# A change to a kernel

A Trainium2 kernel in raw Bass. Each change is traced through the code before it is run; then its result is given, and at the end why.

## The inputs

From the reference program:

~~~python
D_MODEL = 1024
BATCH = 1
SEQ = 512
DEPTH = 2
CHUNK = 64
HEAD_DIM = 64
ROPE_THETA = 10000.0
EPS = 1e-6
NEG = -1e30
SWA_WINDOW = 128
SWA_CHUNKS = SWA_WINDOW // CHUNK
SWA_Q_HEADS = 8
SWA_KV_HEADS = 2
SWA_GROUP = SWA_Q_HEADS // SWA_KV_HEADS
SWA_WIDTH = SWA_Q_HEADS * HEAD_DIM
SWA_KV_WIDTH = SWA_KV_HEADS * HEAD_DIM
SSM_WIDTH = 256
SSM_GROUP_CH = 16
SSM_GROUPS = SSM_WIDTH // SSM_GROUP_CH
SSM_STATE = 64
SSM_DT_MIN = 1e-3
SSM_DT_MAX = 1e-1
FOX_HEADS = 4
FOX_WIDTH = FOX_HEADS * HEAD_DIM
FOX_BLOCK = 128
MIX_WIDTH = SWA_WIDTH + SSM_WIDTH + FOX_WIDTH
D_FF = 2816
IN_SIZES = (SWA_WIDTH, SWA_KV_WIDTH, SWA_KV_WIDTH, SSM_WIDTH, FOX_WIDTH, FOX_WIDTH, FOX_WIDTH, FOX_HEADS)
IN_WIDTH = sum(IN_SIZES)
IN_SPLITS = tuple(int(s) for s in np.cumsum(IN_SIZES)[:-1])
MIX_SPLITS = (SWA_WIDTH, SWA_WIDTH + SSM_WIDTH)
kernel_name = "hymba_swa_s5_fox_macaron_trunk"
~~~

The reference program's inputs, by name, type and shape:

~~~text
x: float32 [1, 512, 1024]
norm_gains: float32 [2, 6, 1024]
ffn1_gate: float32 [2, 1024, 2816]
ffn1_up: float32 [2, 1024, 2816]
ffn1_down: float32 [2, 2816, 1024]
w_in: float32 [2, 1024, 1796]
swa_sinks: float32 [2, 8]
ssm_lambda_re: float32 [2, 16, 64]
ssm_lambda_im: float32 [2, 16, 64]
ssm_log_dt: float32 [2, 16]
ssm_b_re: float32 [2, 16, 64, 16]
ssm_b_im: float32 [2, 16, 64, 16]
ssm_c_re: float32 [2, 16, 16, 64]
ssm_c_im: float32 [2, 16, 16, 64]
ssm_d: float32 [2, 256]
ssm_glu_w: float32 [2, 256, 256]
ssm_glu_b: float32 [2, 256]
fox_f_bias: float32 [2, 4]
mix_norm_gain: float32 [2, 1024]
w_out: float32 [2, 1024, 1024]
ffn2_gate: float32 [2, 1024, 2816]
ffn2_up: float32 [2, 1024, 2816]
ffn2_down: float32 [2, 2816, 1024]
~~~

## The kernel

This version passes the check below. Parts that the changes do not touch are left out, as marked.

~~~python
from contextlib import ExitStack
import numpy as np
import concourse.bass as bass
from concourse import mybir
F32 = mybir.dt.float32
F32R = mybir.dt.float32r
BF16 = mybir.dt.bfloat16
I32 = mybir.dt.int32
ALU = mybir.AluOpType
ACT = mybir.ActivationFunctionType
AX = mybir.AxisListType
P = 128
SEQ = 512
D_MODEL = 1024
DEPTH = 2
N_MLOAD = 3
D_FF = 2816
KD = D_MODEL // P
KF = D_FF // P
KH = KF // 2
TOK = SEQ // P
HD = 64
SWA_HEADS, FOX_HEADS = 8, 4
SWA_PAIRS, FOX_PAIRS = SWA_HEADS // 2, FOX_HEADS // 2
QA0, KA0, VA0, US0, QC0, KC0, VC0, FC0, IN_W = 0, 512, 640, 768, 1024, 1280, 1536, 1792, 1796
STATES = 64
ST = 16 * STATES // P
EPS = 1e-6
NEG = -1e30
SCALE = HD ** -0.5
TRAIL = 3
LAG_N, LAG_T, LAG_PV = 2, 3, 4
PROBS = 3
GELU_C = float(np.sqrt(2.0 / np.pi))
RAW_SLOTS, SPLIT_SLOTS = 4, 2
N_GU, N_DOWN, N_IN, N_OUT = 2 * KF, 2 * KD, 16, KD
U_GU1 = 0
U_DOWN1 = U_GU1 + N_GU
U_IN = U_DOWN1 + N_DOWN
U_OUT = U_IN + N_IN
U_GU2 = U_OUT + N_OUT
U_DOWN2 = U_GU2 + N_GU
U_LAYER = U_DOWN2 + N_DOWN
assert all(u % RAW_SLOTS == 0 for u in (U_DOWN1, U_IN, U_OUT, U_GU2, U_DOWN2, U_LAYER))
COLS = [("us0", US0), ("us1", US0 + P), ("fc", IN_W - P), ("ka", KA0), ("va", VA0),
        ("qa0", QA0), ("qa1", QA0 + P), ("qa2", QA0 + 2 * P), ("qa3", QA0 + 3 * P),
        ("kc0", KC0), ("vc0", VC0), ("qc0", QC0), ("kc1", KC0 + P), ("vc1", VC0 + P), ("qc1", QC0 + P)]
TILE = {name: m for m, (name, _) in enumerate(COLS)}
N_COLS = len(COLS)
N_AHEAD = TILE["kc0"]
PER_BANK = ((N_AHEAD + 1) // 2, N_COLS - (N_AHEAD + 1) // 2)
CUM0 = 96
ITEMS = [("swa", j, None, i, list(range(max(0, i - 1), i + 1))) for j in range(SWA_PAIRS) for i in range(TOK)]
ITEMS += [("fox", h // 2, h, i, list(range(i + 1))) for h in range(FOX_HEADS) for i in range(TOK)]
N_ITEMS = len(ITEMS)
N_PAIRS = SWA_PAIRS + FOX_PAIRS
def units_of(m):
    return (m, 1) if m < TILE["fc"] else (m, 2) if m == TILE["fc"] else (m + 1, 1)
def bank_of(m):
    return (m % 2, m // 2) if m < N_AHEAD else (1, N_AHEAD // 2 + m - N_AHEAD)
def last_item(pr):
    return (pr + 1) * TOK if pr < SWA_PAIRS else SWA_PAIRS * TOK + (pr - SWA_PAIRS + 1) * 2 * TOK
K_ID, K_CAUSAL, K_SWA, K_CMASK, K_COS, K_SIN = 0, 128, 256, 512, 640, 1152
K_ALL = 1664
R_GAIN, R_MIX, R_DSKIP, R_GLUB = 0, 96, 112, 116
R_A = 120
R_LRE, R_LIM, R_LDT = 0, 16, 32
R_B = 48
# ... lines 69 to 84 left out
def build(nc, x, norm_gains, ffn1_gate, ffn1_up, ffn1_down, w_in, swa_sinks, lam_re, lam_im, log_dt,
          b_re, b_im, c_re, c_im, d_skip, glu_w, glu_b, fox_f_bias, mix_gain, w_out,
          ffn2_gate, ffn2_up, ffn2_down, const, out):
    tables = nc.dram_tensor("ssm_tables", (DEPTH * ST, P, 2, SEQ), F32, kind="Internal").ap()
    with ExitStack() as ctx:
        def sb(name, shape, dt=F32):
            return ctx.enter_context(nc.sbuf_tensor(name, shape, dt))
        def sem(name):
            return ctx.enter_context(nc.semaphore(name))
        hT = sb("hT", [P, KD, SEQ])
        xl = sb("xl", [P, KD, SEQ], F32R)
        with ExitStack() as alias:
            yF = alias.enter_context(nc.sbuf_tensor("yF", [P, KD, SEQ], F32))
# ... lines 98 to 123 left out
        with ExitStack() as inside:
            Hh = inside.enter_context(nc.sbuf_tensor("Hh", [P, KF, SEQ], F32R))
            Hl = inside.enter_context(nc.sbuf_tensor("Hl", [P, KF, SEQ], F32R))
# ... lines 127 to 129 left out
        with ExitStack() as alias:
            yM = alias.enter_context(nc.sbuf_tensor("yM", [P, KD, SEQ], F32))
# ... lines 132 to 152 left out
        ps = [ctx.enter_context(nc.psum_tensor(f"ps{b}", [P, SEQ], F32)) for b in range(8)]
        PROJ, S_BANK, PT_BANK, PV_BANK, Y_BANK = (0, 1), (2, 3), 4, 0, 5
        BU_BANK, POST_BANK, PRE_BANK = (6, 7), 6, 7
        DOWN, OUT = (4, 5), (2, 3)
        GLU_BANK = (5, 7)
        BRANCH = ((6, 0, 3, 4 * P), (5, 4, 5, 2 * P), (7, 6, 7, 2 * P))
# ... lines 159 to 241 left out
        def view2(t):
            return t.rearrange("p a b -> p (a b)")
        PRE = {"ffn1": (0, 0, 0), "mixer": (1, 1, 2), "ffn2": (2, 3, 4)}
# ... lines 245 to 260 left out
            def load(n, slot, dst, src):
                sp.wait_ge(w_split, n + 1)
                sp.sem_inc(sp_gate, 1)
                sp.dma_start(dst, src).then_inc(landed[slot], 16)
            def columns(w, l, c0):
                return w[bass.ds(l, 1), :, c0].rearrange("a (k p) f -> p (a k) f", p=P)
            def ffn_loads(l, base_gu, base_down, gate, up, down):
                with sp.Fori(0, KF // 2) as j:
                    for i in range(4):
                        load(l * U_LAYER + j * 4 + base_gu + i, i, raw[:, i, 0:KD, :],
                             columns((gate, up)[i % 2], l, bass.ds(j * (2 * P) + (i // 2) * P, P)))
                with sp.Fori(0, KD // 2) as j:
                    for i in range(4):
                        rows = slice((i % 2) * KH * P, (i % 2 + 1) * KH * P)
                        load(l * U_LAYER + j * 4 + base_down + i, i, raw[:, i, :, :],
                             down[bass.ds(l, 1), rows, bass.ds(j * (2 * P) + (i // 2) * P, P)]
                             .rearrange("a (k p) f -> p (a k) f", p=P))
# ... lines 278 to 298 left out
        def _(pe):
# ... lines 300 to 313 left out
            def three(bank, slot, kw, kx, first, last):
                pe.matmul(bank, wh[:, slot, kw, :], xh[:, kx, :], start=first, stop=False)
                pe.matmul(bank, wh[:, slot, kw, :], xl[:, kx, :], start=False, stop=False)
                return pe.matmul(bank, wl[:, slot, kw, :], xh[:, kx, :], start=False, stop=last)
            def unit_x(n, slot, bank, k0=0, nk=KD):
                pe.wait_ge(w_split, n + RAW_SLOTS + 1)
                for k in range(nk):
                    mm = three(bank, slot, k, k0 + k, k0 + k == 0, k0 + k == KD - 1)
                mm.then_inc(unit_done, 1)
            def first_two(n, banks, xn, ks, sums=None):
                def one(i, k):
                    if k == 0:
                        pe.wait_ge(w_split, n + i + RAW_SLOTS + 1)
                    mm = three(ps[banks[i]][:, :], i, k, k, k == 0, k == KD - 1)
                    if k == KD - 1:
                        mm.then_inc(unit_done, 1)
# ... lines 330 to 341 left out
            def pre_sums(pn):
                def one(d):
                    pe.wait_ge(psq, pn * KD + d + 1)
                    pe.matmul(ps[PRE_BANK][:, :], ones[:, :], sq[:, d % 2, :],
                              start=(d == 0), stop=(d == KD - 1)).then_inc(pre_mm, 1)
                return one
            def post_norm(dn):
                pe.wait_ge(y_used, dn + KD + 2)
                pe.matmul(ps[POST_BANK][:, :], ones[:, :], acc[:, :], start=True, stop=True).then_inc(post_sum, 1)
            def ffn(l, base_gu, base_down, f_ffn, which, d_base):
                _, xi, _ = PRE[which]
                def pair(j, i0):
                    for i in range(i0, 4):
                        if i % 2 == 0:
                            pe.wait_ge(gu_free, l * (2 * KF) + j * 2 + f_ffn * KF + i // 2 + 1)
                        unit_x(l * U_LAYER + j * 4 + base_gu + i, i % 2, ps[i][:, :])
# ... lines 358 to 381 left out
            def mixer(l):
                base = l * U_LAYER + U_IN
                def project(m):
                    b, turn_ = bank_of(m)
                    pe.wait_ge(proj_free[b], l * PER_BANK[b] + turn_ + 1)
                    u0, nu = units_of(m)
                    for h in range(nu):
                        unit_x(base + u0 + h, (u0 + h) % 2, ps[PROJ[b]][:, :], h * (KD // nu), KD // nu)
                def project_half(m, half):
                    b, turn_ = bank_of(m)
                    u = units_of(m)[0]
                    if half == 0:
                        pe.wait_ge(proj_free[b], l * PER_BANK[b] + turn_ + 1)
                        pe.wait_ge(w_split, base + u + RAW_SLOTS + 1)
                    for k in range(half * (KD // 2), (half + 1) * (KD // 2)):
                        mm = three(ps[PROJ[b]][:, :], u % 2, k, k, k == 0, k == KD - 1)
                    if half:
                        mm.then_inc(unit_done, 1)
# ... lines 400 to 412 left out
                def values(v):
                    pe.wait_ge(vt_rdy, l * 3 + v + 1)
                    if v:
                        pe.wait_ge(pt_rdy, l * N_ITEMS + VALUES_AT[v] - LAG_T + 1)
                    for t in range(TOK):
                        mm = pe.transpose(ps[PT_BANK][:, t * P:(t + 1) * P], vT[:, t * P:(t + 1) * P], ident[:, :])
                    mm.then_inc(vt_mm, 1)
                def ssm_in(t):
                    pe.wait_ge(bu_free, l * ST + t + 1)
                    if t == 0:
                        pe.wait_ge(bt_rdy, l * 2 + 2)
                        pe.wait_ge(us_rdy, l * 2 + 2)
                    q = 32 * (t % 4)
                    for ri in range(2):
                        mm = pe.matmul(ps[BU_BANK[ri]][:, :], bT[q:q + 32, ri, t // 4, :], us[q:q + 32, t // 4, :],
                                       start=True, stop=True)
                    mm.then_inc(bu_mm, 1)
                def ssm_out(t):
                    pe.wait_ge(hs_rdy, l * ST + t + 1)
                    q = 32 * (t % 4)
                    bank = ps[Y_BANK]
                    if t == 4:
                        pe.wait_ge(y0_rdy, l * 2 + 1)
                    for ri in range(2):
                        mm = pe.matmul(bank[q:q + 32, :], cT[:, ri, t // 4, q:q + 32], hst[:, ri, :],
                                       start=(ri == 0), stop=(ri == 1), skip_group_check=True)
                    mm.then_inc(sy_mm, 1)
# ... lines 440 to 501 left out
                def branch_sum(d):
                    pe.wait_ge(psq, (l * 4 + 2) * KD + d + 1)
                    bank, first, last, _ = [b for b in BRANCH if b[1] <= d <= b[2]][0]
                    if d == 0:
                        pe.wait_ge(bu_free, l * ST + ST + 1)
                    if d == 4:
                        pe.wait_ge(gl_lg, l * 2 + 1)
                    pe.matmul(ps[bank][:, :], ones[:, :], sq[:, d % 2, :], start=(d == first),
                              stop=(d == last)).then_inc(pre_mm, 1)
                def glu():
                    pe.wait_ge(gl_v, l * 4 + 2)
                    for m in range(2):
                        for k in range(2):
                            mm = pe.matmul(ps[GLU_BANK[m]][:, :], gluw[:, k, m * P:(m + 1) * P], us[:, k, :],
                                           start=(k == 0), stop=(k == 1))
                        mm.then_inc(gl_mm, 1)
# ... lines 518 to 521 left out
                for m in range(2, N_AHEAD):
                    project(m)
                    if m in SSM_IN_AHEAD:
                        ssm_in(SSM_IN_AHEAD[m])
                    if m in SSM_OUT_AHEAD:
                        ssm_out(SSM_OUT_AHEAD[m])
                    if m == TILE["va"] + 2:
                        values(0)
                for s in range(N_ITEMS + LAG_PV):
                    if s in SSM_OUT_AT:
                        ssm_out(SSM_OUT_AT[s])
                    if s in SSM_IN_AT:
                        ssm_in(SSM_IN_AT[s])
                    if s < N_ITEMS:
                        scores(s)
# ... lines 537 to 555 left out
                def out_four(j, i0):
                    for i in range(i0, 4):
                        pe.wait_ge(y_used, l * (3 * KD) + KD + j * 4 + i + 1)
                        unit_x(l * U_LAYER + j * 4 + U_OUT + i, i % 2, ps[OUT[i % 2]][:, :])
# ... lines 560 to 590 left out
            def split(n, q, slot4, slot2, nk):
                act.wait_ge(landed[slot4], q * 16 + 16)
                act.wait_ge(unit_done, n + 1)
                act.activation(wh[:, slot2, 0:nk, :], raw[:, slot4, 0:nk, :], ACT.Copy).then_inc(w_hi, 1)
            def split_first(l, base, i, nk=KD):
                split(l * U_LAYER + base + i, l * (U_LAYER // 4) + base // 4, i, i, nk)
            def root(total, width, r, lns, ln_count, done):
                act.activation(r, total, ACT.Ln, bias=eps_t[:, :], scale=1.0 / width).then_inc(lns, 1)
                act.wait_ge(lns, ln_count)
                act.activation(r, r, ACT.Exp, scale=-0.5).then_inc(done, 1)
            def post_norm(l, q, next_base=None):
                if next_base is not None:
                    split_first(l, next_base, 0)
                act.wait_ge(post_sum, l * 3 + q + 1)
                root(ps[POST_BANK][:, :], D_MODEL, rstd[:, :], ln_rdy, l * 6 + 2 * q + 2, post_r)
                if next_base is not None:
                    split_first(l, next_base, 1)
# ... lines 608 to 620 left out
            def square_out(dn, last_unit, bank):
                act.wait_ge(unit_done, last_unit + SPLIT_SLOTS + 1)
                act.wait_ge(y_used, dn + 1)
                act.activation(sq[:, bank % 2, :], ps[bank][:, :], ACT.Square).then_inc(sq_rdy, 1)
            def ffn(l, base_gu, base_down, f_ffn, d_base):
                def sigmoid(fn):
                    g, e = sig[:, 0, :], sig[:, 1, :]
                    act.wait_ge(si_v, fn * 4 + 1)
                    act.activation(e, g, ACT.Abs).then_inc(si_a, 1)
                    act.wait_ge(si_a, fn * 4 + 1)
                    act.activation(e, e, ACT.Exp, scale=-1.0).then_inc(si_a, 1)
                    act.wait_ge(si_a, fn * 4 + 2)
                    act.activation(e, e, ACT.Ln, bias=ones[:, 0:1]).then_inc(si_a, 1)
                    act.wait_ge(si_v, fn * 4 + 2)
                    act.activation(e, e, ACT.Exp).then_inc(si_a, 1)
                def high(fn, b, f_slice):
                    act.wait_ge(h_full, fn + 1)
                    act.activation(Hh[:, f_slice, :], full[:, b:b + 1, :], ACT.Copy).then_inc(h_hi, 1)
                def pair(j, i0):
                    for i in range(i0, 4):
                        if i0 == 0 or i == 3:
                            split(l * U_LAYER + j * 4 + base_gu + i, l * (U_LAYER // 4) + j + base_gu // 4, i, i % 2, KD)
                        f = j * 2 + i // 2 - 1
                        fn = l * (2 * KF) + f_ffn * KF + f
                        if i % 2 == 0:
                            sigmoid(fn)
                        else:
                            high(fn, 1 - i // 2, bass.ds(f, 1))
# ... lines 649 to 652 left out
                def down_pair(j, peeled):
                    for i in range(4):
                        n = l * U_LAYER + j * 4 + base_down + i
                        split(n, l * (U_LAYER // 4) + j + base_down // 4, i, i % 2, KH)
                        if peeled and i == 0:
                            sigmoid(fn)
                            high(fn, 1, bass.ds(KF - 1, 1))
                        if i % 2 == 1 and not (peeled and i == 1):
                            square_out(l * (3 * KD) + d_base + j * 2 + i // 2 - 1, n - 2, DOWN[1 - i // 2])
# ... lines 662 to 667 left out
                def matrices():
                    act.wait_ge(bt_mm, l * 2 + 1)
                    act.activation(bT[:, :, :, :].rearrange("p a b c -> p (a b c)"), ps[2][:, :], ACT.Copy).then_inc(bt_rdy, 1)
                    act.wait_ge(bt_mm, l * 2 + 2)
                    act.activation(view2(cT[:, 0, :, :]), ps[3][:, 0:2 * P], ACT.Copy).then_inc(act_c, 1)
                    act.activation(view2(cT[:, 1, :, :]), ps[3][:, 2 * P:4 * P], ACT.Copy, scale=-1.0).then_inc(bt_rdy, 1)
                def swap(m, r):
                    act.wait_ge(unit_done, base + units_of(m)[0] + SPLIT_SLOTS + 1)
                    if r:
                        act.wait_ge(qk_rdy, l * (1 + SWA_PAIRS) + r)
                    for q in range(4):
                        o = 32 * (q ^ 1)
                        act.activation(sig[o:o + 32, 1, :], ps[PROJ[bank_of(m)[0]]][32 * q:32 * q + 32, :],
                                       ACT.Copy).then_inc(swp if q == 3 else act_c, 1)
                def values(v):
                    act.wait_ge(vt_mm, l * 3 + v + 1)
                    dst = va[:, :, :] if v == 0 else vc[:, v - 1, :, :]
                    act.activation(view2(dst), ps[PT_BANK][:, :], ACT.Copy).then_inc(v_rdy, 1)
                def forget():
                    r = slice(CUM0, P)
                    act.wait_ge(f_abs, l + 1)
                    act.activation(full[r, 0, :], full[r, 0, :], ACT.Exp, scale=-1.0).then_inc(f_e, 1)
                    act.wait_ge(f_e, l + 1)
                    act.activation(full[r, 0, :], full[r, 0, :], ACT.Ln, bias=ones[r, 0:1]).then_inc(f_ln, 1)
                def split_unit(u):
                    split(base + u, l * (U_LAYER // 4) + (U_IN + u) // 4, u % 4, u % 2,
                          KD // 2 if units_of(TILE["fc"])[0] in (u, u - 1) else KD)
# ... lines 695 to 728 left out
                def turned(n):
                    kind, j, h, i, keys = ITEMS[n]
                    g = l * N_ITEMS + n
                    act.wait_ge(pt_mm, g + 1)
                    if n >= 2:
                        act.wait_ge(pv_mm, g - 1)
                    w = len(keys) * P * (2 if kind == "swa" else 1)
                    act.activation(probT[:, n % 2, 0:w], ps[PT_BANK][:, 0:w], ACT.Copy).then_inc(pt_rdy, 1)
                def pair_out(pr):
                    act.wait_ge(pv_mm, l * N_ITEMS + last_item(pr))
                    dst = qa[:, pr, :] if pr < SWA_PAIRS else qf[:, 2 * (pr - SWA_PAIRS), :]
                    act.activation(dst, ps[PV_BANK][:, :], ACT.Copy).then_inc(o_free, 1)
# ... lines 741 to 753 left out
                def sigmoid_of(z, c, done):
                    act.activation(z, z, ACT.Exp, scale=-c).then_inc(gl_a, 1)
                    act.wait_ge(gl_a, done + 1)
                    act.activation(z, z, ACT.Ln, bias=ones[:, 0:1]).then_inc(gl_a, 1)
                    act.wait_ge(gl_a, done + 2)
                    act.activation(z, z, ACT.Exp, scale=-1.0).then_inc(gl_a, 1)
                def branch_root(b):
                    bank, _, last, width = BRANCH[b]
                    act.wait_ge(pre_mm, (l * 4 + 2) * KD + last + 1)
                    if b == 0:
                        act.wait_ge(sy_mm, l * ST + ST)
                    root(ps[bank][:, :], width, branch_r[b], br_ln, l * 3 + b + 1, br_r)
                def x_high(d):
                    act.wait_ge(x_full, l * KD + d + 1)
                    act.activation(xh[:, d, :], full[:, d % 2, :], ACT.Copy).then_inc(x_hi, 1)
# ... lines 769 to 802 left out
                def out_four(j, i0):
                    for i in range(i0, 4):
                        n = l * U_LAYER + j * 4 + U_OUT + i
                        split(n, l * (U_LAYER // 4) + j + U_OUT // 4, i, i % 2, KD)
                        square_out(l * (3 * KD) + KD + j * 4 + i - 2, n - 2, OUT[i % 2])
# ... lines 808 to 832 left out
        def _(dve):
            V = nc.vector
            steps = [0]
            def link(ins):
                steps[0] += 1
                ins.then_inc(dve_c, 1)
                dve.wait_ge(dve_c, steps[0])
# ... lines 840 to 856 left out
            def s(i):
                return ssm[:, i, :]
            def tt(o, a, b, op):
                link(V.tensor_tensor(s(o), s(a), s(b), op))
# ... lines 861 to 877 left out
            PI = float(np.nextafter(np.float32(np.pi), np.float32(0)))
# ... lines 879 to 900 left out
            def low(n, slot4, slot2, nk):
                dve.wait_ge(w_hi, n + 1)
                V.tensor_tensor(wl[:, slot2, 0:nk, :], raw[:, slot4, 0:nk, :],
                                wh[:, slot2, 0:nk, :].bitcast(F32), ALU.subtract).then_inc(w_split, 1)
            def low_first(l, base, i):
                low(l * U_LAYER + base + i, i, i, KD)
            def x_low(l, which, d):
                _, xi, g = PRE[which]
                dve.wait_ge(x_hi, (l * 4 + xi) * KD + d + 1)
                V.scalar_tensor_tensor(xl[:, d, :], hT[:, d, :], prm[:, bass.ds(l * 48 + g * KD + d, 1)],
                                       xh[:, d, :].bitcast(F32), ALU.mult, ALU.subtract).then_inc(x_rdy, 1)
            def out_tile(l, dn, y, d, half, bank, which, first):
                dve.wait_ge(sq_rdy, dn + 1)
                V.tensor_scalar(y, ps[bank][:, :], prm[:, bass.ds(l * 48 + which * KD + d, 1)], half,
                                ALU.mult, ALU.mult).then_inc(yv, 1)
                if first:
                    V.tensor_copy(acc[:, :], sq[:, bank % 2, :]).then_inc(y_used, 1)
                else:
                    dve.wait_ge(y_used, dn + 2)
                    V.tensor_tensor(acc[:, :], acc[:, :], sq[:, bank % 2, :], ALU.add).then_inc(y_used, 1)
# ... lines 921 to 937 left out
                def silu(fn, b, between):
                    g, e = sig[:, 0, :], sig[:, 1, :]
                    V.tensor_tensor(g, ps[2 * b][:, :], rstd[:, :], ALU.mult).then_inc(si_v, 1)
                    between()
                    dve.wait_ge(si_a, fn * 4 + 3)
                    V.scalar_tensor_tensor(e, g, 0.0, e, ALU.min, ALU.subtract).then_inc(si_v, 1)
                    dve.wait_ge(si_a, fn * 4 + 4)
                    V.tensor_tensor(e, g, e, ALU.mult).then_inc(si_v, 1)
                    dve.wait_ge(si_v, fn * 4 + 3)
                    V.tensor_tensor(e, e, rstd[:, :], ALU.mult).then_inc(si_v, 1)
                def times_up(fn, b, n_up):
                    dve.wait_ge(unit_done, n_up + SPLIT_SLOTS + 1)
                    dve.wait_ge(si_v, fn * 4 + 4)
                    V.tensor_tensor(full[:, b, :], ps[2 * b + 1][:, :], sig[:, 1, :], ALU.mult).then_inc(h_full, 1)
                    dve.wait_ge(h_full, fn + 1)
                    dve.sem_inc(gu_free, 1)
                def low_h(fn, b, f_slice):
                    dve.wait_ge(h_hi, fn + 1)
                    V.tensor_tensor(Hl[:, f_slice, :], full[:, b:b + 1, :], Hh[:, f_slice, :].bitcast(F32),
                                    ALU.subtract).then_inc(h_lo, 1)
# ... lines 958 to 973 left out
                pair(0, 2, True)
                with dve.Fori(1, KF // 2) as j:
                    pair(j, 0)
                fn = l * (2 * KF) + f_ffn * KF + KF - 1
                def down_pair(j, peeled):
                    for i in range(4):
                        n = l * U_LAYER + j * 4 + base_down + i
                        low(n, i, i % 2, KH)
                        if peeled and i == 0:
                            dve.wait_ge(unit_done, l * U_LAYER + base_gu + N_GU - 2 + SPLIT_SLOTS + 1)
                            silu(fn, 1, lambda: low_h(fn - 1, 0, bass.ds(KF - 2, 1)))
                            times_up(fn, 1, l * U_LAYER + base_gu + N_GU - 1)
                            low_h(fn, 1, bass.ds(KF - 1, 1))
                        if i % 2 == 1 and not (peeled and i == 1):
                            d = j * 2 + i // 2 - 1
                            out_tile(l, l * (3 * KD) + d_base + d,
                                     yF[:, bass.ds(d, 1), :].rearrange("p a n -> p (a n)"), d, 0.5,
                                     DOWN[1 - i // 2], post_gain, peeled)
                down_pair(0, True)
                with dve.Fori(1, KD // 2) as j:
                    down_pair(j, False)
                out_tile(l, l * (3 * KD) + d_base + KD - 1, yF[:, KD - 1, :], KD - 1, 0.5, DOWN[1], post_gain, False)
            def mixer(l):
                base = l * U_LAYER + U_IN
                mstep = [0]
                def mlink(ins):
                    mstep[0] += 1
                    ins.then_inc(dve_c, 1)
                    dve.wait_ge(dve_c, l * M_STEPS + setup + mstep[0])
                def complete(m):
                    u0, nu = units_of(m)
                    dve.wait_ge(unit_done, base + u0 + nu - 1 + SPLIT_SLOTS + 1)
                def free(m, done, count):
                    dve.wait_ge(done, count)
                    dve.sem_inc(proj_free[bank_of(m)[0]], 1)
                def rotate(m, r, scale, outs):
                    dve.wait_ge(swp, l * (1 + SWA_PAIRS) + r + 1)
                    mlink(V.scalar_tensor_tensor(sig[:, 0, :], ps[PROJ[bank_of(m)[0]]][:, :], scale, cosr[:, 0, :],
                                                 ALU.mult, ALU.mult))
                    dve.sem_inc(proj_free[bank_of(m)[0]], 1)
                    mlink(V.scalar_tensor_tensor(sig[:, 1, :], sig[:, 1, :], scale, cosr[:, 1, :], ALU.mult, ALU.mult))
                    for dst, rows in outs[:-1]:
                        V.tensor_tensor(dst, sig[rows, 0, :], sig[rows, 1, :], ALU.add).then_inc(dve_c, 1)
                        mstep[0] += 1
                    dst, rows = outs[-1]
                    V.tensor_tensor(dst, sig[rows, 0, :], sig[rows, 1, :], ALU.add).then_inc(qk_rdy, 1)
                def ssm_input(m):
                    complete(m)
                    V.tensor_tensor(us[:, m, :], ps[PROJ[bank_of(m)[0]]][:, :], rstd[:, :], ALU.mult).then_inc(us_rdy, 1)
                    free(m, us_rdy, l * 2 + m + 1)
                def value_columns(m, v):
                    complete(m)
                    if v:
                        dve.wait_ge(vt_mm, l * 3 + v)
                    V.tensor_tensor(vT[:, :], ps[PROJ[bank_of(m)[0]]][:, :], rstd[:, :], ALU.mult).then_inc(vt_rdy, 1)
                    free(m, vt_rdy, l * 3 + v + 1)
                def fox_tile(m, order):
                    complete(m)
                    name = COLS[m][0]
                    dst, scale = (qf, SCALE) if name[0] == "q" else (kf, 1.0)
                    for a in range(2):
                        rows = slice(HD * a, HD * a + HD)
                        V.scalar_tensor_tensor(dst[0:HD, 2 * int(name[2]) + a, :], ps[PROJ[bank_of(m)[0]]][rows, :], scale,
                                               rstd[rows, :], ALU.mult, ALU.mult).then_inc(fox_rdy if a else dve_c, 1)
                    mstep[0] += 1
                    free(m, fox_rdy, l * 4 + order + 1)
                def forget(m):
                    r = slice(CUM0, P)
                    complete(m)
                    mlink(V.tensor_tensor(full[r, 1, :], ps[PROJ[bank_of(m)[0]]][r, :], rstd[r, :], ALU.mult))
                    dve.sem_inc(proj_free[bank_of(m)[0]], 1)
                    mlink(V.tensor_scalar(full[r, 1, :], full[r, 1, :], fbias[r, bass.ds(l, 1)], None, ALU.add))
                    mlink(V.tensor_scalar(full[r, 0, :], full[r, 1, :], -1.0, None, ALU.mult))
                    mlink(V.tensor_tensor(full[r, 0, :], full[r, 0, :], full[r, 1, :], ALU.max))
                    dve.sem_inc(f_abs, 1)
                    mlink(V.tensor_scalar(full[r, 1, :], full[r, 1, :], 0.0, None, ALU.min))
                def forget_sum():
                    r = slice(CUM0, P)
                    dve.wait_ge(f_ln, l + 1)
                    mlink(V.tensor_tensor(full[r, 1, :], full[r, 1, :], full[r, 0, :], ALU.subtract))
                    mlink(V.tensor_tensor_scan(full[r, 0, :], ones[r, 0:1].to_broadcast([32, SEQ]), full[r, 1, :], 0.0,
                                               ALU.mult, ALU.add))
                    mlink(V.tensor_scalar(full[r, 1, :], full[r, 0, :], -1.0, None, ALU.mult))
                    dve.sem_inc(cum_rdy, 1)
                def ssm_tile(t):
                    g = l * ST + t
                    dve.wait_ge(bu_mm, g + 1)
                    dve.wait_ge(tab_ld[t % 2], l * (8 * ST) + (t // 2 + 1) * 16)
                    if t:
                        dve.wait_ge(sc_rdy, g * 2)
                    C, S = tab[:, t % 2, 0, :], tab[:, t % 2, 1, :]
                    for o, (b, c) in enumerate(((0, C), (1, S), (1, C), (0, S))):
                        V.tensor_tensor(rot[:, o, :], ps[BU_BANK[b]][:, :], c, ALU.mult).then_inc(rot_rdy, 1)
                    dve.wait_ge(rot_rdy, g * 6 + 4)
                    dve.sem_inc(bu_free, 1)
                    V.tensor_tensor(rot[:, 0, :], rot[:, 0, :], rot[:, 1, :], ALU.add).then_inc(rot_rdy, 1)
                    V.tensor_tensor(rot[:, 2, :], rot[:, 2, :], rot[:, 3, :], ALU.subtract).then_inc(rot_rdy, 1)
                    dve.wait_ge(rot_rdy, g * 6 + 6)
                    if t:
                        dve.wait_ge(hs_rdy, g)
                    for ri in range(2):
                        V.tensor_tensor_scan(gst[:, ri, :], ssm[:, MAG, bass.ds(l * ST + t, 1)].to_broadcast([P, SEQ]),
                                             rot[:, 2 * ri, :], 0.0, ALU.mult, ALU.add).then_inc(sc_rdy, 1)
                def skip(T):
                    dve.wait_ge(sy_mm, l * ST + 4 * T + 4)
                    V.scalar_tensor_tensor(us[:, T, :], us[:, T, :], prm[:, bass.ds(R_DSKIP + l * 2 + T, 1)],
                                           ps[Y_BANK][:, :], ALU.mult, ALU.add).then_inc(y0_rdy, 1)
                def maxes(n):
                    kind, j, h, i, keys = ITEMS[n]
                    b = n % PROBS
                    nk = len(keys) * P
                    dve.wait_ge(s_mm, l * N_ITEMS + n + 1)
                    if kind == "swa":
                        mlink(V.tensor_reduce(stat[:, b, 0:2],
                                              ps[S_BANK[n % 2]][:, :].rearrange("p (a k) -> p a k", a=2)[:, :, 0:nk],
                                              AX.X, ALU.max, negate=True))
                        V.tensor_tensor(stat[:, b, 0:2], stat[:, b, 0:2],
                                        nsinks[:, bass.ds(l, 1), 2 * j:2 * j + 2].rearrange("p a h -> p (a h)"),
                                        ALU.min).then_inc(s_max, 1)
                    else:
                        V.tensor_reduce(stat[:, b, 0:1], ps[S_BANK[n % 2]][:, 0:nk], AX.X, ALU.max,
                                        negate=True).then_inc(s_max, 1)
                def norms(n):
                    kind, j, h, i, keys = ITEMS[n]
                    b = n % PROBS
                    nk = len(keys) * P
                    dve.wait_ge(s_exp, l * N_ITEMS + n + 1)
                    if kind == "swa":
                        mlink(V.tensor_tensor(stat[:, b, 2:4], stat[:, b, 2:4], stat[:, b, 4:6], ALU.add))
                        mlink(V.reciprocal(stat[:, b, 2:4], stat[:, b, 2:4]))
                        V.tensor_scalar(prob[:, b, 0:nk], prob[:, b, 0:nk], stat[:, b, 2:3], None,
                                        ALU.mult).then_inc(dve_c, 1)
                        mstep[0] += 1
                        V.tensor_scalar(prob[:, b, 2 * P:2 * P + nk], prob[:, b, 2 * P:2 * P + nk],
                                        stat[:, b, 3:4], None, ALU.mult).then_inc(s_prob, 1)
                    else:
                        mlink(V.reciprocal(stat[:, b, 2:3], stat[:, b, 2:3]))
                        V.tensor_scalar(prob[:, b, 0:nk], prob[:, b, 0:nk], stat[:, b, 2:3], None,
                                        ALU.mult).then_inc(s_prob, 1)
                def x_tile(d):
                    b = 0 if d < 4 else 1 if d < 6 else 2
                    src = qa[:, d, :] if d < 4 else us[:, d - 4, :] if d < 6 else qf[:, 2 * (d - 6), :]
                    dve.wait_ge(br_r, l * 3 + b + 1)
                    if d >= 2:
                        dve.wait_ge(x_rdy, (l * 4 + 2) * KD + d - 1)
                    V.scalar_tensor_tensor(full[:, d % 2, :], src, prm[:, bass.ds(R_MIX + l * 8 + d, 1)],
                                           branch_r[b], ALU.mult, ALU.mult).then_inc(x_full, 1)
                def x_tile_low(d):
                    dve.wait_ge(x_hi, (l * 4 + 2) * KD + d + 1)
                    V.tensor_tensor(xl[:, d, :], full[:, d % 2, :], xh[:, d, :].bitcast(F32),
                                    ALU.subtract).then_inc(x_rdy, 1)
                def low_unit(u):
                    low(base + u, u % 4, u % 2, KD // 2 if units_of(TILE["fc"])[0] in (u, u - 1) else KD)
                low_unit(2)
                dve.wait_ge(pre_r, l * 3 + 2)
                dve.wait_ge(m_load[0], l * (16 * N_MLOAD) + 16 * N_MLOAD)
                rotated = 0
                for u in range(2, N_AHEAD + 3):
                    if u > 2:
                        low_unit(u)
                    if u == 2:
                        ssm_input(0)
                    if u == 3:
                        ssm_input(1)
                        for i in range(2):
                            mlink(V.tensor_tensor(cosr[:, i, :], cosr[:, i, :], rstd[:, :], ALU.mult))
                    m = u - 3
                    name = COLS[m][0] if m >= TILE["fc"] else ""
                    if name == "fc":
                        forget(m)
                    elif name == "ka":
                        dve.wait_ge(kz_zero, l + 1)
                        rotate(m, rotated, 1.0, [(kz[64 * a:64 * a + 64, 2 * kv + a, :], slice(64 * kv, 64 * kv + 64))
                                                 for kv in range(2) for a in range(2)])
                        rotated += 1
                    elif name[:2] == "qa":
                        rotate(m, rotated, SCALE, [(qa[:, int(name[2]), :], slice(0, P))])
                        rotated += 1
                    elif name == "va":
                        value_columns(m, 0)
                    if m == TILE["fc"] + 2:
                        forget_sum()
                    if u in SSM_AHEAD:
                        ssm_tile(SSM_AHEAD[u])
                u2, a2, g2 = view2(us[:, :, :]), view2(rot[:, 0:2, :]), view2(gst[:, :, :])
                for s_ in range(N_ITEMS + LAG_N):
                    if s_ < N_ITEMS:
                        maxes(s_)
                    if s_ >= LAG_N:
                        norms(s_ - LAG_N)
                    if s_ in SSM_AT:
                        ssm_tile(SSM_AT[s_])
                    if s_ - 2 in PROJECT_AT:
                        m = PROJECT_AT[s_ - 2]
                        if COLS[m][0][0] == "v":
                            value_columns(m, 1 + int(COLS[m][0][2]))
                        else:
                            fox_tile(m, [n_ for n_, _ in COLS if n_[:2] in ("kc", "qc")].index(COLS[m][0]))
                        if m + 2 < N_COLS:
                            low_unit(units_of(m + 2)[0])
                    if s_ == 7:
                        skip(0)
                    if s_ == 16:
                        skip(1)
                        dve.wait_ge(y0_rdy, l * 2 + 2)
                        mlink(V.tensor_tensor(a2, u2, u2, ALU.mult))
                        mlink(V.tensor_scalar(a2, a2, 0.044715, 1.0, ALU.mult, ALU.add))
                        mlink(V.tensor_tensor(g2, a2, u2, ALU.mult))
                        V.tensor_scalar(g2, g2, -25.0, None, ALU.max).then_inc(gl_v, 1)
                    if s_ == 17:
                        dve.wait_ge(gl_a, l * 9 + 3)
                        V.tensor_tensor(u2, u2, g2, ALU.mult).then_inc(gl_v, 1)
                    if s_ == 20:
                        dve.wait_ge(gl_mm, l * 2 + 2)
                        for m in range(2):
                            V.tensor_scalar(gst[:, m, :], ps[GLU_BANK[m]][:, :],
                                            prm[:, bass.ds(R_GLUB + l * 2 + m, 1)], -40.0,
                                            ALU.add, ALU.max).then_inc(gl_lg, 1)
                    if s_ in (21, 22):
                        m = s_ - 21
                        dve.wait_ge(gl_a, l * 9 + 6 + 3 * m)
                        V.tensor_tensor(us[:, m, :], us[:, m, :], gst[:, m, :], ALU.mult).then_inc(gl_v, 1)
                    if s_ in XLO_AT:
                        x_tile_low(XLO_AT[s_])
                    if s_ in XHI_AT:
                        x_tile(XHI_AT[s_])
                    if s_ == 31:
                        low_first(l, U_OUT, 0)
                        low_first(l, U_OUT, 1)
                x_tile(6)
                x_tile(7)
                x_tile_low(6)
                x_tile_low(7)
                def out_four(j, i0):
                    for i in range(i0, 4):
                        low(l * U_LAYER + j * 4 + U_OUT + i, i, i % 2, KD)
                        d = j * 4 + i - 2
                        out_tile(l, l * (3 * KD) + KD + d, yM[:, bass.ds(d, 1), :].rearrange("p a n -> p (a n)"), d,
                                 1.0, OUT[i % 2], 3, i0 == 2 and i == 2)
                out_four(0, 2)
                with dve.Fori(1, N_OUT // 4) as j:
                    out_four(j, 0)
                for i in (2, 3):
                    out_tile(l, l * (3 * KD) + KD + 4 + i, yM[:, 4 + i, :], 4 + i, 1.0, OUT[i % 2], 3, False)
                assert mstep[0] == M_STEPS, (mstep[0], M_STEPS)
            M_STEPS = 8 + 2 + 5 + 2 * SWA_PAIRS + 4 + 4 * SWA_PAIRS * TOK + FOX_HEADS * TOK + 3
            with dve.Fori(0, DEPTH) as l:
                low_first(l, U_GU1, 0)
                low_first(l, U_GU1, 1)
                for d in range(KD):
                    x_low(l, "ffn1", d)
                ffn(l, U_GU1, U_DOWN1, 0, 0, 1)
                post_norm(l, 0, lambda d: yF[:, d, :], "mixer", U_IN)
                mixer(l)
                post_norm(l, 1, lambda d: yM[:, d, :], "ffn2", U_GU2)
                ffn(l, U_GU2, U_DOWN2, 1, 2 * KD, 5)
                post_norm(l, 2, lambda d: yF[:, d, :])
        @block.gpsimd
        def _(pool):
            G = nc.gpsimd
            def await_(semaphore, value):
                pool.wait_ge(semaphore, value)
                pool.sem_inc(pool_gate, 1)
            (LR, LI, LDT, DT, MAG, TH, KK, RR, SN, SH, CS, ABR, ABI, T1, T2, DEN, ZR, ZI) = range(18)
            pool.memset(fbias[:, :], 0.0).then_inc(pool_c, 1)
            pool.wait_ge(pool_c, 1)
            pool.dma_start(fbias[P - FOX_HEADS:P, :], fox_f_bias.rearrange("l h -> h l"),
                           allow_slow_non_contiguous=True).then_inc(s_small, 16)
            pool.dma_start(sinks[:, :, :].rearrange("p l h -> p (l h)"),
                           swa_sinks.rearrange("l h -> (l h)").unsqueeze(0).to_broadcast([P, DEPTH * SWA_HEADS]))\
                .then_inc(s_small, 16)
            pool.wait_ge(s_ssm, 4)
            LOG1, LOG32 = 5, 4
            batch_steps = 2 + 2 * (LOG1 + LOG32)
            with pool.Fori(0, DEPTH) as l:
                n = [0]
                layer0 = l * (batch_steps + ST * 4) + 1
                def settle(ins):
                    n[0] += 1
                    ins.then_inc(pool_c, 1)
                    await_(pool_c, layer0 + n[0])
                def wide(i, w):
                    return wk[:, i, :].unsqueeze(2).to_broadcast([P, ST, w])
                def doubling(t, log):
                    G.memset(t[:, 0, :, 0:1], 1.0)
                    settle(G.memset(t[:, 1, :, 0:1], 0.0))
                    for w in [2 ** i for i in range(log)]:
                        lo, hi = slice(0, w), slice(w, 2 * w)
                        a = tabt[:, 0, 0:ST * w].rearrange("p (c w) -> p c w", w=w)
                        b = tabt[:, 1, 0:ST * w].rearrange("p (c w) -> p c w", w=w)
                        G.tensor_tensor(a, t[:, 1, :, lo], wide(1, w), ALU.mult)
                        G.tensor_tensor(b, t[:, 1, :, lo], wide(0, w), ALU.mult)
                        G.tensor_tensor(t[:, 0, :, hi], t[:, 0, :, lo], wide(0, w), ALU.mult)
                        G.tensor_tensor(t[:, 1, :, hi], t[:, 0, :, lo], wide(1, w), ALU.mult)
                        G.tensor_tensor(wk[:, 2:4, :], wk[:, 0:2, :], wk[:, 0:2, :], ALU.mult)
                        settle(G.tensor_tensor(wk[:, 4, :], wk[:, 0, :], wk[:, 1, :], ALU.mult))
                        G.tensor_tensor(t[:, 0, :, hi], t[:, 0, :, hi], a, ALU.subtract)
                        G.tensor_tensor(t[:, 1, :, hi], t[:, 1, :, hi], b, ALU.add)
                        G.tensor_tensor(wk[:, 0, :], wk[:, 2, :], wk[:, 3, :], ALU.subtract)
                        settle(G.tensor_tensor(wk[:, 1, :], wk[:, 4, :], wk[:, 4, :], ALU.add))
                G.tensor_copy(wk[:, 0, :], ssm[:, CS, bass.ds(l * ST, ST)])
                G.tensor_copy(wk[:, 1, :], ssm[:, SN, bass.ds(l * ST, ST)])
                doubling(tab1, LOG1)
                doubling(tab32, LOG32)
                assert n[0] == batch_steps
                with pool.Fori(0, ST) as c:
                    for half in range(2):
                        def fine(r):
                            return tab1[:, r, bass.ds(c, 1), :].to_broadcast([P, 8, 32])
                        def coarse(r):
                            return tab32[:, r, bass.ds(c, 1), 8 * half:8 * half + 8]\
                                .rearrange("p c a -> p (c a)").unsqueeze(2).to_broadcast([P, 8, 32])
                        def grid(t, r):
                            return t[:, r, :].rearrange("p (a b) -> p a b", b=32)
                        G.tensor_tensor(grid(tabw, 0), coarse(0), fine(0), ALU.mult)
                        G.tensor_tensor(grid(tabt, 0), coarse(1), fine(1), ALU.mult)
                        G.tensor_tensor(grid(tabw, 1), coarse(0), fine(1), ALU.mult)
                        G.tensor_tensor(grid(tabt, 1), coarse(1), fine(0), ALU.mult).then_inc(pool_c, 1)
                        k = layer0 + batch_steps + c * 4 + 2 * half
                        await_(pool_c, k + 1)
                        G.tensor_tensor(tabw[:, 0, :], tabw[:, 0, :], tabt[:, 0, :], ALU.subtract)
                        G.tensor_tensor(tabw[:, 1, :], tabw[:, 1, :], tabt[:, 1, :], ALU.add).then_inc(pool_c, 1)
                        await_(pool_c, k + 2)
                        pool.dma_start(tables[bass.ds(l * ST + c, 1), :, :, half * (SEQ // 2):(half + 1) * (SEQ // 2)]
                                       .rearrange("c p r s -> p (c r) s"), tabw[:, :, :]).then_inc(tab_st, 16)
                        await_(tab_st, l * (32 * ST) + c * 32 + half * 16 + 16)
            pool.wait_ge(s_small, 32)
            setup = 1 + DEPTH * (batch_steps + ST * 4)
            def load_table(l, t):
                pool.dma_start(tab[:, t % 2, :, :],
                               tables[bass.ds(l * ST + t, 1)].rearrange("c p r s -> p (c r) s")).then_inc(tab_ld[t % 2], 16)
            with pool.Fori(0, DEPTH) as l:
                n = [0]
                def settle(ins):
                    n[0] += 1
                    ins.then_inc(pool_c, 1)
                    await_(pool_c, l * POOL_STEPS + setup + n[0])
                await_(y_used, l * (3 * KD) + KD + 2)
                for ri, (b, c) in enumerate(((b_re, c_re), (b_im, c_im))):
                    for g in range(2):
                        pool.dma_start(bnat[64 * g:64 * g + 64, ri, :, :],
                                       b[bass.ds(l, 1)].rearrange("a (t g) s c -> g s (a t) c", g=2)[g]).then_inc(m_load[1], 16)
                    pool.dma_start(cnat[:, ri, :, :],
                                   c[bass.ds(l, 1)].rearrange("a (T g) c s -> (g c) (a T) s", T=2)).then_inc(m_load[1], 16)
                pool.dma_start(cmask[:, :], const[:, K_CMASK:K_COS]).then_inc(m_load[0], 16)
                pool.dma_start(view2(cosr[:, :, :]), const[:, K_COS:K_ALL]).then_inc(m_load[0], 16)
                pool.dma_start(gluw[:, :, :], glu_w[bass.ds(l, 1)].rearrange("a (k p) n -> p (a k) n", p=P)).then_inc(m_load[0], 16)
                load_table(l, 0)
                load_table(l, 1)
                await_(m_load[1], l * 96 + 96)
                zr = ssm[:, ZR, bass.ds(l * ST, ST)].unsqueeze(2).to_broadcast([P, ST, 16])
                zi = ssm[:, ZI, bass.ds(l * ST, ST)].unsqueeze(2).to_broadcast([P, ST, 16])
                t1 = gst[:, 0, 0:P].rearrange("p (a b) -> p a b", b=16)
                t2 = gst[:, 0, P:2 * P].rearrange("p (a b) -> p a b", b=16)
                G.memset(bbd[:, :, :, :], 0.0)
                for ri in range(2):
                    G.tensor_tensor(t1, bnat[:, ri, :, :], zr, ALU.mult)
                    settle(G.tensor_tensor(t2, bnat[:, 1 - ri, :, :], zi, ALU.mult))
                    for g in range(2):
                        r = slice(64 * g, 64 * g + 64)
                        settle(G.tensor_tensor(bbd[r, ri, :, 16 * g:16 * g + 16], t1[r], t2[r],
                                               ALU.add if ri else ALU.subtract))
                pool.sem_inc(bb_rdy, 1)
                await_(m_load[0], l * 48 + 48)
                for ri in range(2):
                    for T in range(2):
                        for g in range(2):
                            last = G.tensor_tensor(cbd[:, ri * 2 + T, g * 64:g * 64 + 64], cnat[:, ri, T, :],
                                                   cmask[:, g * 64:g * 64 + 64], ALU.mult)
                settle(last)
                pool.sem_inc(bb_rdy, 1)
                G.memset(kz[:, :, :], 0.0).then_inc(kz_zero, 1)
                await_(kz_zero, l + 1)
                G.memset(kf[HD:HD + 2, :, :], 1.0)
                settle(G.memset(qf[HD:HD + 2, :, :], 1.0))
                for t in range(ST):
                    g = l * ST + t
                    await_(sc_rdy, (g + 1) * 2)
                    if t:
                        await_(sy_mm, g)
                    C, S = tab[:, t % 2, 0, :], tab[:, t % 2, 1, :]
                    im_s, im_c = view2(tabw[:, :, :]), view2(tabt[:, :, :])
                    G.tensor_tensor(hst[:, 0, :], gst[:, 0, :], C, ALU.mult)
                    G.tensor_tensor(im_s, gst[:, 1, :], S, ALU.mult)
                    G.tensor_tensor(hst[:, 1, :], gst[:, 0, :], S, ALU.mult)
                    settle(G.tensor_tensor(im_c, gst[:, 1, :], C, ALU.mult))
                    G.tensor_tensor(hst[:, 0, :], hst[:, 0, :], im_s, ALU.subtract)
                    G.tensor_tensor(hst[:, 1, :], hst[:, 1, :], im_c, ALU.add).then_inc(hs_rdy, 1)
                    if t + 2 < ST:
                        await_(hs_rdy, g + 1)
                        load_table(l, t + 2)
                    if 1 <= t <= FOX_HEADS:
                        await_(cum_rdy, l + 1)
                        h = t - 1
                        r = P - FOX_HEADS + h
                        pool.dma_start(qf[HD:HD + 1, h, :], full[r:r + 1, 0, :]).then_inc(aug_ld, 16)
                        pool.dma_start(kf[HD + 1:HD + 2, h, :], full[r:r + 1, 1, :]).then_inc(aug_ld, 16)
                assert n[0] == POOL_STEPS
EXP_LN_SET = 6
POOL_STEPS = 2 + 4 + 2 + ST
SQUARE_AT = {12: 0, 13: 1, 16: 2, 20: 3, 22: 4, 23: 5, 28: 6}
SUM_AT = {13: 0, 14: 1, 17: 2, 21: 3, 23: 4, 24: 5, 29: 6}
PROJECT_AT = {0: 9, 4: 10, 8: 11, 12: 12, 16: 13, 19: 14}
VALUES_AT = (None, 7, 19)
SSM_IN_AHEAD, SSM_IN_AT = {2: 0, 5: 1, 8: 2}, {1: 3, 3: 4, 5: 5, 8: 6, 10: 7}
SSM_OUT_AHEAD, SSM_OUT_AT = {6: 0}, {1: 1, 3: 2, 5: 3, 8: 4, 10: 5, 12: 6, 15: 7}
SSM_AHEAD, SSM_AT = {4: 0, 7: 1, 10: 2}, {1: 3, 4: 4, 6: 5, 9: 6, 11: 7}
XHI_AT = {24: 0, 25: 1, 26: 2, 27: 3, 28: 4, 29: 5}
XLO_AT = {25: 0, 26: 1, 27: 2, 28: 3, 29: 4, 30: 5}
_INS = ["x", "norm_gains", "ffn1_gate", "ffn1_up", "ffn1_down", "w_in", "swa_sinks", "ssm_lambda_re",
        "ssm_lambda_im", "ssm_log_dt", "ssm_b_re", "ssm_b_im", "ssm_c_re", "ssm_c_im", "ssm_d", "ssm_glu_w",
        "ssm_glu_b", "fox_f_bias", "mix_norm_gain", "w_out", "ffn2_gate", "ffn2_up", "ffn2_down"]
def kernel(**inputs):
    import concourse.bacc as bacc
    from concourse.bass_utils import run_bass_kernel_spmd
    nc = bacc.Bacc("TRN2", target_bir_lowering=False, num_devices=1)
    arrays, args = {}, []
    for name in _INS:
        a = np.ascontiguousarray(inputs[name])
        arrays[f"in_{name}"] = a
        args.append(nc.dram_tensor(f"in_{name}", a.shape, mybir.dt.from_np(a.dtype), kind="ExternalInput").ap())
    arrays["const"] = constants()
    args.append(nc.dram_tensor("const", (P, K_ALL), F32, kind="ExternalInput").ap())
    args.append(nc.dram_tensor("out", (1, SEQ, D_MODEL), F32, kind="ExternalOutput").ap())
    build(nc, *args)
    r = run_bass_kernel_spmd(nc, [arrays], core_ids=[0])
    return r.results[0]["out"]
~~~

## The check

Each version is built for the chip and then run in the instruction-level simulator with its race detector on. The run must end, and the outputs must be finite and agree with the reference within bounds. A version can fail by a data race, a semaphore race, a deadlock, NaN or inf, wrong values, a read of memory that it has not written, or a refusal by the build. The simulator fills memory that was never written with NaN and refuses most reads of bytes that still belong to an earlier tile.

## Change 1, to the kernel above

~~~diff
--- before.py
+++ after.py
@@ -1375,9 +1375,9 @@
 SUM_AT = {13: 0, 14: 1, 17: 2, 21: 3, 23: 4, 24: 5, 29: 6}
 PROJECT_AT = {0: 9, 4: 10, 8: 11, 12: 12, 16: 13, 19: 14}
 VALUES_AT = (None, 7, 19)
-SSM_IN_AHEAD, SSM_IN_AT = {2: 0, 5: 1, 8: 2}, {1: 3, 3: 4, 5: 5, 8: 6, 10: 7}
-SSM_OUT_AHEAD, SSM_OUT_AT = {6: 0}, {1: 1, 3: 2, 5: 3, 8: 4, 10: 5, 12: 6, 15: 7}
-SSM_AHEAD, SSM_AT = {4: 0, 7: 1, 10: 2}, {1: 3, 4: 4, 6: 5, 9: 6, 11: 7}
+SSM_IN_AHEAD, SSM_IN_AT = {2: 0, 4: 1, 7: 2}, {0: 3, 2: 4, 4: 5, 7: 6, 9: 7}
+SSM_OUT_AHEAD, SSM_OUT_AT = {5: 0, 8: 1}, {1: 2, 3: 3, 6: 4, 8: 5, 11: 6, 13: 7}
+SSM_AHEAD, SSM_AT = {4: 0, 6: 1, 9: 2}, {0: 3, 3: 4, 5: 5, 8: 6, 10: 7}
 XHI_AT = {24: 0, 25: 1, 26: 2, 27: 3, 28: 4, 29: 5}
 XLO_AT = {25: 0, 26: 1, 27: 2, 28: 3, 29: 4, 30: 5}
 _INS = ["x", "norm_gains", "ffn1_gate", "ffn1_up", "ffn1_down", "w_in", "swa_sinks", "ssm_lambda_re",
~~~

### Trace

1. The diff has one hunk, three table lines.
- `SSM_IN_AHEAD/SSM_IN_AT`: PE places for `ssm_in` (banks 6, 7; `bu_free`, `bu_mm`) move one step earlier, except t=0.
- `SSM_OUT_AHEAD/SSM_OUT_AT`: PE places for `ssm_out` (bank 5; `hs_rdy`, `y0_rdy`, `sy_mm`). t=0 goes to m=5, t=1 to m=8, t=2..7 to s=1, 3, 6, 8, 11, 13.
- `SSM_AHEAD/SSM_AT`: DVE places for `ssm_tile` (`rot`, `gst`; `bu_mm`, `tab_ld`, `hs_rdy`, `sc_rdy`) move to u=4, 6, 9 and s_=0, 3, 5, 8, 10.

2. Constants: ST = 16*64/128 = 8. TILE gives us0=0, us1=1, fc=2, ka=3, va=4, qa0..qa3=5..8, N_AHEAD=9. All three tables still name each t of 0..7 once, in increasing order, so counts per layer are unchanged.

3. First trips, layer 0. PE m=2 runs `ssm_in(0)` as before. At m=4 `project(4)` needs unit 5 split (DVE u=5) and `proj_free[0]` from `forget` (u=5). Then `ssm_in(1)` waits `bu_free` for tile 0, which DVE runs at u=4. Does DVE u=6 `ssm_tile(1)` block something that PE needs first? It needs `bu_mm` 2, issued after `project(4)`, whose needs end at u=5. It also needs `hs_rdy` 1, from Pool t=0, which needs only `sc_rdy` 2. The `rotate` of ka at u=6 precedes the tile, so `project(5)` is not starved. Closed.

4. PE m=5: `ssm_out(0)` waits `hs_rdy` 1, met by Pool t=0. PE m=7: `project(7)` needs unit 8 (u=8) and the bank freed by qa0 at u=8. `ssm_in(2)` needs tile 1, at u=6. DVE u=9 `ssm_tile(2)` needs `bu_mm` 3, `tab_ld[0]` 32 (Pool after t=0) and `hs_rdy` 2. Pool t=1 needs `sy_mm` 1, from `ssm_out(0)` at m=5, so that holds. PE m=8: `ssm_out(1)` waits `hs_rdy` 2, met by the same Pool trip.

5. Tile 1 now precedes `forget_sum` (u=7). Pool at t=1 waits `cum_rdy`, but only after it has incremented `hs_rdy` and issued `load_table(l, 3)`. DVE u=7 waits on nothing from Pool, so the wait ends.

6. Main loop, s=0..5. PE s=0 `ssm_in(3)` needs tile 2 (u=9). DVE s_=0 tile 3 needs `hs_rdy` 3, that is Pool t=2 with `sy_mm` 2, from m=8. PE s=1 `ssm_out(2)` needs `hs_rdy` 3. PE s=2 `ssm_in(4)` needs tile 3 (s_=0). PE s=3 `ssm_out(3)` needs `hs_rdy` 4: Pool t=3 with tile 3 and `sy_mm` 3. DVE s_=3 tile 4 and s_=5 tile 5 (`hs_rdy` 5, Pool t=4 with `sy_mm` 4) have their producers earlier. PE s=4 `ssm_in(5)` needs tile 4 at s_=3, whose `maxes(3)` needs `scores(3)`, already issued. No cycle here.

7. PE s=6: `SSM_OUT_AT` now holds 6: 4, so `ssm_out(4)` runs before `scores(6)`. It executes `if t == 4: pe.wait_ge(y0_rdy, l * 2 + 1)`. Who raises `y0_rdy` to 1 in layer 0? Only `skip`, in the printed code: `skip(0)` under `if s_ == 7` and `skip(1)` under `if s_ == 16`. The later `dve.wait_ge(y0_rdy, l * 2 + 2)` fits exactly two increments per layer.

8. Can DVE reach s_=7 while PE stands at s=6? DVE s_=6 begins with `maxes(6)`, which waits `s_mm` 7, and s_=7 begins with `maxes(7)`, which waits `s_mm` 8. The body of `scores` is left out. Its calls are printed: at s=6 PE has made six of them, `scores(0)` to `scores(5)`. With one `s_mm` step per item, as `maxes` counts, `s_mm` stays at 6. `scores(6)` lies behind the blocked wait in PE's stream, and the Trainium skill's architecture page gives each engine its own stream and program counter, synchronised only by semaphores. PE waits for DVE s_=7, and DVE waits at s_=6 for PE.

9. Cross-check with the old table: `ssm_out(4)` stood at s=8, after `scores(7)`, so DVE could complete s_=7 and run `skip(0)`. Moving it to s=6 (even s=7 would stop `maxes(7)`) breaks that.

10. Remaining places: `ssm_out(7)` at s=13 precedes `skip(1)` at s_=16, so its `sy_mm` 8 would be in time. `branch_sum` at d=0 needs tile 7 (s_=10), before s=13. Bank 5 stays protected by the `y0_rdy` wait, so the early placement gives no race; it gives a stop.

11. Forecast: the ahead phase and s=0..5 of layer 0 should proceed, then PE should wait at s=6 for `y0_rdy` 1 while DVE waits for `s_mm` 7. This holds on every schedule and no earlier fault was found, so a deadlock is expected.

Verdict before the run: it deadlocks (chance of passing: 3 in 100).

### Result

The version deadlocked.

~~~text
DeadlockException: Deadlock detected!
simulate(): machine quiescent with 14 timeline(s) still parked — deadlock:
  Core 0: PE waits for DVE, DVE waits for PE.
  The program has branches, so an instruction said to be still to come may never run.
  Core 0: PE is stuck at I-1666 (Matmult, kernel.py:437): ssm_output_ready (Sem178) is 0 and must be >= 1. DVE I-5970 (TensorScalarPtr, kernel.py:1079) would add 1, but comes 25 instructions after I-5925, where DVE is stuck; 1 more instruction would add to it.
  Core 0: DVE is stuck at I-5925 (TensorReduce, kernel.py:1087): scores_ready (Sem170) is 6 and must be >= 7. PE I-1525 (Matmult, kernel.py:454) adds 1 on each pass of its loop, and PE is stuck in that loop at I-1666; 31 more instructions would add to it.
  Core 0: ACT is stuck at I-3971 (EventSemaphore, just before kernel.py:736): probs_transposed (Sem174) is 3 and must be >= 4. PE I-1590 (Matmult, kernel.py:477) adds 1 on each pass of its loop, and PE is stuck in that loop at I-1666; 31 more instructions would add to it.
  Core 0: SP is stuck at I-340 (EventSemaphore, just before kernel.py:264): weight_split_ready (Sem105) is 77 and must be >= 78. DVE I-4924 (TensorTensor, kernel.py:903) adds 1 on each pass of its loop, and DVE is stuck in that
~~~

## Trying a fix

Step 8 found it: PE's `ssm_output_ready` 0 of 1 is `y0_rdy`; DVE's `scores_ready` 6 of 7 is `s_mm` in `maxes(6)`. Entry `6: 4` set it off. A repair needs `skip(0)` by `s_ == 5`; moving it keeps every new table place.

~~~diff
--- before.py
+++ after.py
@@ -1172,5 +1172,5 @@
                         if m + 2 < N_COLS:
                             low_unit(units_of(m + 2)[0])
-                    if s_ == 7:
+                    if s_ == 5:
                         skip(0)
                     if s_ == 16:
~~~

At `s_ == 5`, `maxes(5)` needs `scores(5)`, and `skip(0)` needs `sy_mm` 4 from `ssm_out(3)` at s=3; both precede the wait at s=6. That `sy_mm` count also puts the four reads of `us[:, 0, :]` before its overwrite. Counts and `M_STEPS` stay. Later tiles find `hs_rdy` in time: `ssm_out(4)` serves tile 6, `ssm_out(5)` tile 7. The left-out loop lines are the remaining risk, a small one. Chance of passing: 93 in 100.

The patched version passed the check.

The run confirms that no stop is left with every table place of change 1 kept; the patched version was not run on a chip. The patch cures the fault and gives up no part of the change. "A repair needs" is too strong: `ssm_out(4)` could instead return to s=8, with `ssm_out(5)` moved behind it. "Four reads" counts the `ssm_in` calls; each issues two matmuls, so eight read `us[:, 0, :]`.

## Why change 1 failed

The deciding rule is that a wait moved earlier in one engine's stream needs its increment reachable without work queued behind that wait. It comes from the code's waits, with the architecture page's statement that each engine has its own instruction stream and that engines synchronise only through semaphores. A chip would hang too (not run), since neither `y0_rdy` nor `s_mm` can rise.

The trace in hindsight. The forecast of the deadlock was right. Steps 7 and 8 decided it, and step 9 names what protected the passing kernel. Step 8 took one `s_mm` step per item without the body of `scores`; the message's value at that point bears it out. Steps 3 to 6 also rest on left-out lines, such as parts of ACT's mixer code and the body of `scores`; the result, stopping at s=6, settles that the earlier places proceed in layer 0. Step 1 lists `u=4` among the places that `ssm_tile` moves to, but tile 0 already stood there. Step 10's account of s=13 lies beyond the stop in the failing run; the patched version gets through it.

To carry over. When a schedule table moves a step earlier on one engine, list every wait inside it, conditional ones included (here `t == 4`), and check that the increment's place on the other engine comes before that engine's first wait that depends, directly or through a third engine, on work queued behind the moved step.
